# A change to a kernel

A Trainium2 kernel in raw Bass. Each change is traced through the code before it is run; then its result is given, and at the end why.

## The inputs

From the reference program:

~~~python
D_MODEL = 1024
BATCH = 1
SEQ = 512
DEPTH = 2
GRID_W = 64
CTX_LEN = 256
N_EVEN = (DEPTH + 1) // 2
N_ODD = DEPTH // 2
FOURIER_GROUPS = 4
FOURIER_DIM = 128
FOURIER_WIDTH = FOURIER_GROUPS * FOURIER_DIM
NA_HEADS = 8
NA_HEAD_DIM = 64
NA_WIDTH = NA_HEADS * NA_HEAD_DIM
NA_KH_MAX = 8
NA_KW = 16
AB_IN = FOURIER_WIDTH + 3 * NA_WIDTH
AB_OUT = FOURIER_WIDTH + NA_WIDTH
DIFF_HEADS = 8
DIFF_HEAD_DIM = 64
DIFF_V_DIM = 2 * DIFF_HEAD_DIM
DIFF_QK_WIDTH = DIFF_HEADS * 2 * DIFF_HEAD_DIM
DIFF_V_WIDTH = DIFF_HEADS * DIFF_V_DIM
ROPE_THETA = 10000.0
Q_BLOCK = 128
MLP_HIDDEN = 4 * D_MODEL
NORM_EPS = 1e-6
SUBLN_EPS = 1e-5
NEG_INF = -1e30
kernel_name = 'hybrid_fourier_natten_diffattn_dit'
_drawn_inputs = setup_inputs
def setup_inputs(seed: int = 0) -> dict:
    key = jax.random.key(seed)
    ks = jax.random.split(key, 22)
    D = D_MODEL
    def nrm(k, shape, scale):
        return jax.random.normal(k, shape, jnp.float32) * scale
    return {
        'x': nrm(ks[0], (BATCH, SEQ, D), 1.0),
        'c': nrm(ks[1], (BATCH, D), 1.0),
        'ctx': nrm(ks[2], (BATCH, CTX_LEN, D), 1.0),
        'c_ctx': nrm(ks[3], (D,), 1.0),
        'w_mod': nrm(ks[4], (DEPTH, D, 6 * D), 0.5 * D ** -0.5),
        'b_mod': nrm(ks[5], (DEPTH, 6 * D), 0.02),
        'norm_mix_g': 1.0 + nrm(ks[6], (DEPTH, D), 0.02),
        'norm_mlp_g': 1.0 + nrm(ks[7], (DEPTH, D), 0.02),
        'w_mlp_in': nrm(ks[8], (DEPTH, D, MLP_HIDDEN), D ** -0.5),
        'w_mlp_out': nrm(ks[9], (DEPTH, MLP_HIDDEN, D), MLP_HIDDEN ** -0.5),
        'w_in_ab': nrm(ks[10], (N_EVEN, D, AB_IN), D ** -0.5),
        'w_out_ab': nrm(ks[11], (N_EVEN, AB_OUT, D), AB_OUT ** -0.5),
        'na_rpb': nrm(ks[12], (N_EVEN, NA_HEADS, 2 * NA_KH_MAX - 1, 2 * NA_KW - 1), 0.1),
        'w_qkv_diff': nrm(ks[13], (N_ODD, D, 2 * DIFF_QK_WIDTH + DIFF_V_WIDTH), D ** -0.5),
        'w_out_diff': nrm(ks[14], (N_ODD, DIFF_V_WIDTH, D), DIFF_V_WIDTH ** -0.5),
        'diff_lq1': nrm(ks[15], (N_ODD, DIFF_HEAD_DIM), 0.1),
        'diff_lk1': nrm(ks[16], (N_ODD, DIFF_HEAD_DIM), 0.1),
        'diff_lq2': nrm(ks[17], (N_ODD, DIFF_HEAD_DIM), 0.1),
        'diff_lk2': nrm(ks[18], (N_ODD, DIFF_HEAD_DIM), 0.1),
        'diff_subln_g': 1.0 + nrm(ks[19], (N_ODD, DIFF_V_DIM), 0.02),
        'final_norm_g': 1.0 + nrm(ks[20], (D,), 0.02),
    }
def setup_inputs(seed=0):
    import zlib
    import numpy as np
    out = dict(_drawn_inputs(seed))
    spreads = {}
    factors = {'norm_mix_g': 8.0,
     'norm_mlp_g': 4.524,
     'na_rpb': 8.0,
     'diff_lq1': 6.785,
     'diff_lk1': 8.0,
     'diff_lq2': 7.208,
     'diff_lk2': 200.0,
     'diff_subln_g': 200.0,
     'final_norm_g': 25.963}
    for name, (base, spread) in spreads.items():
        noise = np.random.default_rng([zlib.crc32(name.encode()), seed]).standard_normal(out[name].shape)
        drawn = base * np.exp(spread * noise) if base else spread * noise
        out[name] = jnp.asarray(drawn.astype(out[name].dtype))
    for name, factor in factors.items():
        out[name] = (out[name] * factor).astype(out[name].dtype)
    return out
~~~

## The kernel

This version passes the check below. Parts that the changes do not touch are left out, as marked.

~~~python
from contextlib import ExitStack, contextmanager
import numpy as np
import concourse.bass as bass
from concourse import mybir
F32 = mybir.dt.float32
F32R = mybir.dt.float32r
ALU = mybir.AluOpType
ACT = mybir.ActivationFunctionType
AX = mybir.AxisListType
P = 128
D = 1024
KT = D // P
# ... lines 13 to 80 left out
def build(nc, t):
    ctx = ExitStack()
    with ctx:
# ... lines 84 to 152 left out
        t2h, t2l, t2f = (at(n, [P, 4, TOK // 2], dt, t2_at + o) for n, dt, o in
                         (("t2h", F32R, 0), ("t2l", F32R, half), ("t2f", F32, half)))
        t3h, t3l, t3f = (at(n, [P, 4, TOK // 2], dt, t3_at + o) for n, dt, o in
                         (("t3h", F32R, 0), ("t3l", F32R, half), ("t3f", F32, half)))
        t4h, t4l, t4f = (at(n, [P, 4, TOK // 2], dt, t4_at + o) for n, dt, o in
                         (("t4h", F32R, 0), ("t4l", F32R, half), ("t4f", F32, half)))
        t1f = at("t1f", [P, 4, TOK // 2], F32, scr + size(4, TOK))
# ... lines 160 to 262 left out
        tf_made = sem("tf_made")
        t_hi = sem("t_hi")
        t_lo = sem("t_lo")
# ... lines 266 to 293 left out
        dsteps = sem("dsteps")
# ... lines 295 to 398 left out
        EVEN = TOK // 2
# ... lines 400 to 441 left out
        H0, H1 = slice(0, EVEN), slice(EVEN, TOK)
        def quarter(b, q):
            i, tok = ((0, H1), (1, H1), (0, H0), (1, H0))[q]
# ... lines 445 to 456 left out
        def _(sp):
# ... lines 458 to 465 left out
            for dst, name in ((ident, "ident"), (lam_in, "lam"), (b_mod, "b_mod"), (gains, "gains"), (mask, "mask"),
                              (subg, "subln")):
                sp.dma_start(dst[:], t[name]).then_inc(consts_in, 16)
# ... lines 469 to 556 left out
                        load_unit(r + j)
                load_mod(cs[-1] + 1, range(4))
            for c in (8, 9):
                for k in range(4 if c == 8 else 0, 8, 2):
                    if c == 8 or k < 4:
                        load_unit(M0 + LAST_R + 4 + (k - 4 if c == 8 else 4 + k) // 2)
                    load_mod(c, (k, k + 1))
            for r in range(LAST_R + 8, LAST_R + 12):
                load_unit(M0 + r)
            sp.wait_ge(norm_rows, 6)
            sp.wait_ge(mod_done, PE_MODS + 10)
            sp.dma_start(cosb[:], t["cos"]).then_inc(table_in, 16)
            sp.dma_start(sinb[:], t["sin"]).then_inc(table_in, 16)
            for u in range(FIRST["k1"], FIRST["out1"]):
                load_unit(raw_of(u) + SLOTS)
            sp.wait_ge(kl1, 2)
            sp.dma_start(oneh[:], t["oneh"]).then_inc(oneh_in, 16)
            for u in range(FIRST["out1"], FIRST["mlp1"]):
                load_unit(raw_of(u) + SLOTS)
            sp.wait_ge(unit_done, FIRST["out1"] + 1)
            load_mod(10, range(4))
            for i in range(16):
                load_unit(raw_of(FIRST["mlp1"] + i) + SLOTS)
                if i in MOD_LATE:
                    load_mod(*MOD_LATE[i])
            with sp.Fori(1, HID_BLOCKS - 1) as b:
                for i in range(16):
                    load_unit_b(raw_of(FIRST["mlp1"] + i) + SLOTS, b)
            for i in range(16 - SLOTS):
                load_unit(raw_of(FIRST["mlp1"] + i) + SLOTS + 48)
            for k in range(KT):
                sp.wait_ge(out_made, k + 1)
                sp.dma_start(t["out"][:, k, 0:256], out_t[:, k, 0:256]).then_inc(out_stored, 16)
            for n, k in enumerate((0, 1, 5, 2, 3, 6, 4, 7)):
                if k < 5:
                    sp.wait_ge(out_made, KT + k + 1)
                else:
                    sp.wait_ge(out_pool, k - 4)
                sp.dma_start(t["out"][:, k, 256:LAT], out_t[:, k, 256:LAT]).then_inc(out_stored, 16)
            sp.wait_ge(out_stored, 32 * KT)
        @block.gpsimd
        def _(pool):
            def low(u, pieces=1, b=None):
                pool.wait_ge(hi_made, u + 1 if b is None else u + 1 + 16 * b)
                r, s = raw_of(u), u % SLOTS
                src = w_sum if r is None else raw[:, r % SLOTS]
                for p in range(pieces):
                    sl = slice(p * (1024 // pieces), (p + 1) * (1024 // pieces))
                    ins = nc.gpsimd.tensor_tensor(w_lo[:, s, sl], src[:, sl], w_hi[:, s, sl].bitcast(F32),
                                                  op=ALU.subtract)
                ins.then_inc(lo_made, 1)
            def lows(first, last, split=0):
                for u in range(first + AHEAD, last + AHEAD):
                    low(u, 4)
            def norm(i, nxt):
                if i:
                    low(nxt + AHEAD, 4)
                tok = part(i, 1)[3]
                for k in range(KT):
                    if i == 0 and k == 4:
                        low(nxt + AHEAD, 4)
                    if k == 0 or i == 0 and k == 4:
                        pool.wait_ge(h_made, step(i, 1, k))
                    pool.wait_ge(hh_made, step(i, 1, k) + 1)
                    nc.gpsimd.tensor_tensor(h_lo[:, k, tok], tmp_b[:, k % 2, tok], h_hi[:, k, tok].bitcast(F32),
                                            op=ALU.subtract).then_inc(h_made, 1)
            def first_mlp():
                def summed(dst, a, b, op):
                    for p in range(4):
                        sl = slice(256 * p, 256 * p + 256)
                        ins = nc.gpsimd.tensor_tensor(dst[:, sl], a[:, sl], b[:, sl], op=op)
                    ins.then_inc(w_sums, 1)
                for w in range(4, 8):
                    low(M0 + w, 4)
                for b in range(1, BLOCKS):
                    w, r, n = M0 + block_first(b), M0 + block_raw(b), 4 * (b - 1)
                    a11, a21, a12, a22 = (raw[:, (r + j) % SLOTS] for j in range(4))
                    def raw_here(j):
                        pool.wait_ge(raw_in[(r + j) % SLOTS], 16 * ((r + j) // SLOTS + 1))
                    def outer_sums():
                        raw_here(1)
                        raw_here(3)
                        if b == 1:
                            pool.wait_ge(t_lo, 2)
                        else:
                            pool.wait_ge(lo_made, M0 + block_first(b - 1) + 4)
                        summed(w_sum, a21, a22, ALU.add)
                        raw_here(0)
                        pool.wait_ge(w_sums, n + 1)
                        summed(a21, a11, a21, ALU.subtract)
                    if b < 7:
                        outer_sums()
                    low(w, 4)
                    pool.wait_ge(w_sums, n + 2)
                    pool.wait_ge(lo_made, w + 1)
                    summed(a11, w_sum, a11, ALU.subtract)
                    low(w + 1, 4)
                    raw_here(2)
                    pool.wait_ge(w_sums, n + 3)
                    pool.wait_ge(lo_made, w + 2)
                    summed(w_sum, a12, a11, ALU.subtract)
                    for j in range(2, 11 if b < 6 else 7):
                        low(w + j, 4)
                for w in range(8):
                    low(M0 + LAST_W + w, 4)
                for u in range(AHEAD):
                    low(M1 + u, 4)
            def mlp():
                u0 = FIRST["mlp1"] + AHEAD + 1
                with pool.Fori(0, HID_BLOCKS - 1) as b:
                    for i in range(16):
                        low(u0 + i, 4, b)
                for i in range(15 - AHEAD):
                    low(u0 + 48 + i, 4)
            for u in range(AHEAD):
                low(u, 4)
            norm(0, FIRST["f"])
            lows(FIRST["f"] + 1, FIRST["out0"] - 2)
            def bias_masked(hp):
                pool.wait_ge(bias_in[hp % 2], 32 * (hp // 2 + 1))
                for i in range(2):
                    bv = bias[:, hp % 2, i].rearrange("p v (c r) -> p v c r", r=ROWS)
                    for v in range(3):
                        ins = nc.gpsimd.tensor_tensor(bv[:, v], mask[:, v].unsqueeze(2).broadcast_to([P, 32, ROWS]),
                                                      bv[:, v], op=ALU.subtract)
                ins.then_inc(bias_ok, 1)
                pool.wait_ge(bias_ok, hp + 1)
            def bias_low(hp, v):
                for i in range(2):
                    pool.wait_ge(bh_made, 6 * hp + 2 * v + i + 1)
                    nc.gpsimd.tensor_tensor(bias_lo[:, hp % 2, i, v], bias[:, hp % 2, i, v], bias_hi[i][v][:].bitcast(F32),
                                            op=ALU.subtract).then_inc(bl_made, 1)
            def heads_low(hp):
                if hp == 1:
                    pool.wait_ge(unit_done, FIRST["out0"])
                pool.wait_ge(qh_made, hp + 1)
                nc.gpsimd.tensor_tensor(q_lo[hp][:], q0[:, hp], q_hi[hp][:].bitcast(F32), op=ALU.subtract).then_inc(ql_made, 1)
                pool.wait_ge(kh_made, hp + 1)
                nc.gpsimd.tensor_tensor(k_lo[hp][:], k0[:, hp], k_hi[hp][:].bitcast(F32), op=ALU.subtract).then_inc(kl_made, 1)
            def out_low(j):
                hp, sl = j // 3, slice(256 * (j % 3), 256 * (j % 3) + 256)
                pool.wait_ge(oh_made, j + 1)
                nc.gpsimd.tensor_tensor(o0_lo[:, hp, sl], o0_raw[j % 2][:], o0_hi[:, hp, sl].bitcast(F32),
                                        op=ALU.subtract).then_inc(ol_made, 1)
            heads_low(0)
            bias_masked(0)
            lows(FIRST["out0"] - 2, FIRST["out0"] - 1)
            for v in range(3):
                bias_low(0, v)
            lows(FIRST["out0"] - 1, FIRST["out0"])
            for hp in range(HPAIRS):
                more = hp + 1 < HPAIRS
                if more:
                    bias_masked(hp + 1)
                if hp:
                    out_low(3 * hp - 3)
                if more:
                    bias_low(hp + 1, 0)
                if hp:
                    out_low(3 * hp - 2)
                if more:
                    heads_low(hp + 1)
                    bias_low(hp + 1, 1)
                if hp:
                    out_low(3 * hp - 1)
                if more:
                    bias_low(hp + 1, 2)
# ... lines 724 to 779 left out
        def _(act):
# ... lines 781 to 798 left out
            def first_mlp():
                def turn_high(j, dst, src):
                    act.wait_ge(tf_made, (2, 3, 2, 4)[j])
                    nc.scalar.activation(dst, src, ACT.Copy).then_inc(t_hi, 1)
# ... lines 803 to 818 left out
                turn_high(0, h_hi[:, 0:4, H1], t1f[:])
                turn_high(1, t2h[:], t2f[:])
                turn_high(2, t3h[:], t3f[:])
                turn_high(3, t4h[:], t4f[:])
# ... lines 823 to 1010 left out
            for name, dst, scale in (("q0", q0, -1.0 / 8), ("k0", k0, 1.0)):
                for i in range(4):
# ... lines 1013 to 1015 left out
                    for bank, c0, n in even:
                        ins = nc.scalar.activation(dst[:, i, c0:c0 + n], ps[:, 2 * (u % 2) + bank, 0:n],
# ... lines 1018 to 1200 left out
        def _(dve):
            st = Steps(dve, dsteps)
            V = nc.vector
            tt = V.tensor_tensor
            def mod_step(c, k):
# ... lines 1206 to 1208 left out
                for v in range(vs):
                    if k == 0:
                        ins = V.tensor_scalar(mod_acc[:, v], w, cact[:, 0, v:v + 1], None, ALU.mult)
                    else:
                        dve.wait_ge(dsteps, st.n + 1 - vs)
                        ins = V.scalar_tensor_tensor(out=mod_acc[:, v], in0=w, scalar=cact[:, k, v:v + 1],
                                                     in1=mod_acc[:, v], op0=ALU.mult, op1=ALU.add)
# ... lines 1216 to 1219 left out
                if k == KT - 1:
                    st.wait(V.tensor_copy(acc_hi[:, 0:vs], mod_acc[:, 0:vs]))
                    tt(acc_lo[:, 0:vs], mod_acc[:, 0:vs], acc_hi[:, 0:vs].bitcast(F32), op=ALU.subtract).then_inc(mod_summed, 1)
            def early_steps(m, ks):
                acc = early_acc[m % 2]
                for k in ks:
                    dve.wait_ge(big_in[2][k // 4], mod_slot(m)[1])
                    for v in range(2):
                        if k == 0:
                            ins = V.tensor_scalar(acc[:, v], mod_w[2][:, k], cact[:, 0, v:v + 1], None, ALU.mult)
                        else:
                            dve.wait_ge(dsteps, st.n - 1)
                            ins = V.scalar_tensor_tensor(out=acc[:, v], in0=mod_w[2][:, k], scalar=cact[:, k, v:v + 1],
                                                         in1=acc[:, v], op0=ALU.mult, op1=ALU.add)
# ... lines 1234 to 1238 left out
            def early_split(m):
                st.wait(V.tensor_copy(acc_hi[:], early_acc[m % 2][:]))
                tt(early_lo[m % 2][:], early_acc[m % 2][:], acc_hi[:].bitcast(F32), op=ALU.subtract).then_inc(mod_summed, 1)
# ... lines 1242 to 1247 left out
            def extract(m, bank, buf, vs):
                idb = ident[:].unsqueeze(1).broadcast_to([P, 4, P])
                acc = buf[:].rearrange("p v (c q) -> p v c q", c=4)
                for v in range(vs):
                    ins = tt(acc[:, v], ps[:, bank + v].rearrange("p (c q) -> p c q", c=4), idb, op=ALU.mult)
# ... lines 1253 to 1255 left out
                st.wait(V.tensor_reduce(modr[:, 0:vs], acc[:, 0:vs], AX.X, ALU.add))
                for v in range(vs):
                    ins = tt(mods[:, m, v], modr[:, v], b_mod[:, m], op=ALU.add)
                ins.then_inc(mod_done, 1)
            def scales(i, halves=(0, 1)):
                m = 12 * (i // 2) + 2 * (1 + 3 * (i % 2))
                vs = 2 if i < 3 else 1
                for a in halves:
                    dve.wait_ge(mod_done, (2 + 2 * a, PE_MODS, PE_MODS + 10, PE_MODS + 10)[i])
                    st.wait(V.scalar_tensor_tensor(out=gs[:, i, 0:vs, 4 * a:4 * a + 4], in0=mods[:, m + a, 0:vs, :], scalar=1.0,
                                                   in1=gains[:, i, 4 * a:4 * a + 4].unsqueeze(1).broadcast_to([P, vs, 4]),
                                                   op0=ALU.add, op1=ALU.mult))
            def sum_squares(i, m):
# ... lines 1269 to 1272 left out
                else:
                    dve.wait_ge(sq_summed, WHOLE[i] + m)
                    tt(ssum[:, 0:n], ssum[:, 0:n], tmp_b[:, m % 2, 0:n], op=ALU.add).then_inc(sq_summed, 1)
            def sum_part(i, m, j):
# ... lines 1277 to 1281 left out
                tt(ssum[:, tok], ssum[:, tok], tmp_b[:, m % 2, tok], op=ALU.add).then_inc(sqp_summed[j], 1)
# ... lines 1283 to 1289 left out
            def add_part(i, m, j):
# ... lines 1291 to 1298 left out
                V.scalar_tensor_tensor(out=x[:, m, cols], in0=ps[:, 2 * (u % 2) + j, 0:width(cols)],
                                       scalar=gate((i - 1) // 2, 2 if i % 2 else 5, v, m), in1=x[:, m, cols],
                                       op0=ALU.mult, op1=ALU.add).then_inc(x_added if j else first_added, 1)
# ... lines 1302 to 1309 left out
            def h_low(i, k):
# ... lines 1311 to 1314 left out
                V.scalar_tensor_tensor(out=h_lo[:, k, tok], in0=tmp_a[:, k % 2, tok], scalar=gate(i // 2, 3 * (i % 2), v, k),
                                       in1=h_hi[:, k, tok].bitcast(F32), op0=ALU.add, op1=ALU.subtract).then_inc(h_made, 1)
# ... lines 1317 to 1338 left out
                h_low(i, 0)
                add_part(i, 6, 1)
                t_part(i, 0, 2)
                h_low(i, 1)
                sum_part(i, 6, 1)
                t_part(i, 0, 3)
                h_low(i, 2)
                add_part(i, 7, 1)
                t_part(i, 0, 4)
                h_low(i, 3)
                sum_part(i, 7, 1)
                t_part(i, 0, 5)
                h_low(i, 4)
                t_part(i, 0, 6)
                h_low(i, 5)
                norm_root(i, 1)
                t_part(i, 0, 7)
                h_low(i, 6)
                h_low(i, 7)
                for k in range(KT):
                    t_part(i, 1, k)
            def first_norm(half):
                ks = range(4 * half, 4 * half + 4)
                for k in ks:
                    t_part(0, 0, k)
                    if k > ks[0]:
                        h_low(0, k - 1)
                h_low(0, ks[-1])
                for k in ks:
                    t_part(0, 1, k)
            def result(j, k):
                cols = part(4, j)[2]
                V.scalar_tensor_tensor(out=out_t[:, k, cols], in0=xl[:, k, cols], scalar=gains[:, 4, k:k + 1],
                                       in1=ps[:, 6 + j, 0:width(cols)], op0=ALU.mult, op1=ALU.mult).then_inc(out_made, 1)
            def last_tail():
                tail(4)
                sum_part(4, 5, 1)
                dve.wait_ge(lo_made, UNITS)
                dve.wait_ge(norm_rows, 9)
                for m in (6, 7):
                    for k in range(3 * m - 18, 3 * m - 15):
                        result(0, k)
                    add_part(4, m, 1)
                    if m < KT - 1:
                        sum_part(4, m, 1)
                norm_root(4, 1)
                for k in (6, 7):
                    result(0, k)
                dve.wait_ge(norm_rows, 10)
                dve.wait_ge(rows_copied, 1)
                for k in range(5):
                    result(1, k)
            def add_x(layer, units, par, i, m, count):
                dve.wait_ge(unit_done, units)
                add_pieces(layer, par, i, m, count)
            def add_pieces(layer, par, i, m, count):
                if not isinstance(count, int) or count:
                    dve.wait_ge(x_added, count)
                pieces = [(xl[:, i], 0, 0, slice(0, LAT))]
                if layer == 0:
                    pieces = [(xl[:, i, 0:EVEN], 0, 0, slice(0, EVEN)), (xl[:, i, EVEN:LAT], 0, 1, slice(0, LAT - EVEN)),
                              (xc[:, i], 1, 1, slice(LAT - EVEN, EVEN))]
                for x, v, bank, cols in pieces:
                    ins = V.scalar_tensor_tensor(out=x, in0=ps[:, 2 * par + bank, cols], scalar=gate(layer, m, v, i),
                                                 in1=x, op0=ALU.mult, op1=ALU.add)
                ins.then_inc(x_added, 1)
            def hidden(b, i):
                a, n = ha(1, b, i), LAT
                dve.wait_ge(relu_made, a + 1)
                if i >= 2:
                    dve.wait_ge(hid_made, a - 1)
                ins = tt(tmp_b[:, i % 2, 0:n], tmp_a[:, i % 2, 0:n], tmp_a[:, i % 2, 0:n], op=ALU.mult)
                ins.then_inc(relu_used, 1)
                dve.wait_ge(relu_used, a + 1)
                st.wait(V.tensor_copy(hid_hi[:, i, 0:n], tmp_b[:, i % 2, 0:n]))
                tt(hid_lo[:, i, 0:n], tmp_b[:, i % 2, 0:n], hid_hi[:, i, 0:n].bitcast(F32),
                   op=ALU.subtract).then_inc(hid_made, 1)
            def first_mlp():
                def turn_low(j, lo, src, hi):
                    dve.wait_ge(t_hi, j + 1)
# ... lines 1419 to 1433 stand in the diff
                def first_low(i):
# ... lines 1435 to 1441 stand in the diff
                for i in range(3):
                    first_low(i)
# ... lines 1444 to 1452 stand in the diff
                    for j in (0, 1, 3):
                        dve.wait_ge(raw_in[(r + j) % SLOTS], 16 * ((r + j) // SLOTS + 1))
                    dve.wait_ge(lo_made, M0 + block_first(b - 1) + 4)
                    tt(w_sum[:], a21, a22, op=ALU.add).then_inc(w_sums, 1)
                    dve.wait_ge(w_sums, n + 1)
                    tt(a21, a11, a21, op=ALU.subtract).then_inc(w_sums, 1)
                def add_tile(b, m):
                    w = M0 + block_first(b) + (7 if b else 4) + m // 2
                    if m % 2:
                        dve.wait_ge(unit_done, w + 1)
                    else:
                        dve.wait_ge(tile_done, 4 * b + m // 2 + 1)
                    add_pieces(0, 2 + m % 2, m, 5, xa(0, b, m))
                def steps(c, ks):
# ... lines 1467 to 1482 stand in the diff
                        dve.wait_ge(unit_done, M0 + block_first(b) + p + 1)
                        dve.wait_ge(s_copied, 3 * (b - 1) + (3, 2, 1)[q])
                        if q < 2 and b < 7:
                            dve.wait_ge(x_added, xa(0, min(b, 6) - 1, 7) + 1)
                        elif q < 2:
                            dve.wait_ge(hq_made, 4 * b)
                        tt(quarter_ps(b, q), part_ps(b, side), quarter(b, q)[2], op=ALU.add).then_inc(s_added, 1)
                    def low(q):
                        hi, lo, _ = quarter(b, q)
                        dve.wait_ge(hq_hi, 4 * b + q + 1)
                        tt(lo, quarter_ps(b, q), hi.bitcast(F32), op=ALU.subtract).then_inc(hq_made, 1)
                    early = 4 if b < 5 else 6
                    steps(c, range(early))
                    joined(1, 3, 0)
                    steps(c, range(early, early + 1))
                    low(0)
                    joined(0, 4, 1)
                    steps(c, range(early + 1, early + 2))
                    if b == 6:
                        outer_sums(7)
                    low(1)
                    if b == 6:
                        extract_late(c, 4)
                    joined(1, 5, 2)
                    low(2)
                    low(3)
                    if b < 5:
                        for m in range(8):
                            add_tile(b, m)
                            if m < 2:
                                steps(c, range(6 + m, 7 + m))
                            if m == 4:
                                extract_late(c, 0)
                    elif b == 5:
                        add_tile(b, 0)
                        add_tile(b, 1)
                        extract_late(c, 0)
                        for m in range(2, 6):
                            steps(c + 1, range(2 * m - 4, 2 * m - 2))
                            add_tile(b, m)
                        add_tile(b, 6)
                        extract_late(c + 1, 0)
                        add_tile(b, 7)
                for m in range(4):
                    add_x(0, M0 + LAST_W + m + 1, (M0 + LAST_W + m) % 2, m, 5, ADDED[2] + m)
                    if m == 0:
                        extract_late(7, 4)
                        steps(8, range(4))
                    elif m == 1:
                        steps(8, range(4, 8))
                    elif m == 2:
                        extract_late(8, 4)
                        steps(9, range(6))
                    if m:
                        sum_squares(2, m - 1)
                steps(9, range(6, 8))
            def mlp():
                u0 = FIRST["mlp1"]
                def blk(b, first, last):
                    for i in range(12 if last else 16):
                        u = u0 + i
                        if i < 8:
                            hidden(b, i)
                        else:
                            if first and i in (8, 12):
                                dve.wait_ge(mod_done, PE_MODS + i // 4 + 9)
                            add_x(1, u + 16 * b + 1, u % 2, i - 8, 5, xa(1, b, i - 8))
                            if last and i > 8:
                                sum_squares(4, i - 9)
                        if first:
                            if 2 <= i < 6:
                                mod_step(10, 2 * i - 4)
                                mod_step(10, 2 * i - 3)
                            elif i == 7:
                                extract_late(10, 6)
                            elif i in (8, 9):
                                for k in range(4 * i - 32, 4 * i - 28):
                                    mod_step(11, k)
                            elif i == 10:
                                extract_late(11, 6)
# ... lines 1563 to 1574 left out
            st.wait(V.tensor_scalar(ctmp[:], ctmp[:], 1.0, None, ALU.add))
            st.wait(V.reciprocal(ctmp[:], ctmp[:]))
            st.wait(tt(cact[:], cond[:], ctmp[:], op=ALU.mult))
            V.tensor_copy(cact_wide[:, :, 0:2], cact[:]).then_inc(cact_ok, 1)
            def half_add(m):
                dve.wait_ge(half_turned, half_index(m) + 1)
                c = chunk_of(m)
                tt(mods[:, c], ps[:, mod_banks(m)[1], 0:8].rearrange("p (c v) -> p v c", v=2),
                   b_mod[:, c].unsqueeze(1).broadcast_to([P, 2, 4]), op=ALU.add).then_inc(mod_done, 1)
            dve.wait_ge(x_in, 32)
            tt(ssum[:, 0:LAT], xl[:, 0], xl[:, 0], op=ALU.mult).then_inc(sq_made, 1)
            tt(ssum[:, LAT:TOK], xc[:, 0], xc[:, 0], op=ALU.mult).then_inc(sq_summed, 1)
# ... lines 1587 to 1590 left out
            tt(lam_t[0:HD, 0:2], lam[:, :, 0], lam[:, :, 1], op=ALU.mult).then_inc(lam_ok, 1)
            V.tensor_reduce(group_sum[:], ident[:].rearrange("p (g v) -> p v g", g=4)[:, 0:2], AX.X, ALU.add).then_inc(group_ok, 1)
# ... lines 1593 to 1611 left out
            def f_low(i):
                u = FIRST["f"] + i
                dve.wait_ge(f_hi_s, i + 1)
                for bank, c0, n, cols in f_parts(i):
                    ins = tt(cols(f_lo), f_ps(i, bank, c0, n), cols(f_hi).bitcast(F32), op=ALU.subtract)
# ... lines 1617 to 1625 left out
            tt(dft_lo[:], dft_raw[:], dft_hi[:].bitcast(F32), op=ALU.subtract).then_inc(dft_lo_s, 1)
# ... lines 1627 to 1637 left out
            for m in range(4):
                dve.wait_ge(u_hi_s, m + 1)
                tt(u_pair(u_lo, 4 + m // 2, m % 2), ps[:, V_BANK[m]], u_pair(u_hi, 4 + m // 2, m % 2).bitcast(F32),
                   op=ALU.subtract).then_inc(u_lo_s, 1)
            for p in range(5):
                if p < 4:
# ... lines 1644 to 1646 left out
                    for e in range(2):
                        tt(u_pair(u_sum, 2 * half + e, g), u_pair(u_sum, 2 * half + 1, g), ps[:, V_BANK[(5 + 2 * p) % 6]],
                           op=ALU.subtract if e else ALU.add).then_inc(u_sum_s, 1)
                if p:
                    g, half = fold(p - 1)
                    for e in range(2):
                        dve.wait_ge(u_hi_s, 3 + 2 * p + e)
                        tt(u_pair(u_lo, 2 * half + e, g), u_pair(u_sum, 2 * half + e, g),
                           u_pair(u_hi, 2 * half + e, g).bitcast(F32), op=ALU.subtract).then_inc(u_lo_s, 1)
            scales(1)
            for g in range(2):
                dve.wait_ge(y_hi_s, 1 + g)
                sl = slice(2 * g, 2 * g + 2)
                tt(y_lo[:, sl, LAT:TOK], ps[:, 4 + g].rearrange("p (g c) -> p g c", g=2),
                   y_hi[:, sl, LAT:TOK].bitcast(F32), op=ALU.subtract).then_inc(y_lo_s, 1)
            for e in range(2):
                for g in range(4):
                    dve.wait_ge(y_hi_s, 3 + 4 * e + (g | 1))
                    tt(y_half(y_lo, g, e), y_ps(g, e), y_half(y_hi, g, e).bitcast(F32),
# ... lines 1666 to 1681 left out
            def out_scaled(j):
                dve.wait_ge(rows_out, j + 1)
                tt(o0_raw[j % 2][:], ps[:, 6 + j % 2, 0:256], o0_raw[j % 2][:], op=ALU.mult).then_inc(od_made, 1)
# ... lines 1685 to 1711 left out
            for i in range(16):
                u = FIRST["k1"] + i
                src = ps[:, 2 * (i % 3), 0:LAT]
                dst = k1[:, i, 0:LAT] if i < 8 else q1[:, i - 8]
# ... lines 1716 to 1722 left out
                st.wait(tt(dst, rt[:, 1], rt[:, 2], op=ALU.add))
# ... lines 1724 to 1741 left out
            def combine(n):
                d = 29 + 2 * (n % 3)
                V.scalar_tensor_tensor(out=aprob[:, n % 3, 0], in0=aprob[:, n % 3, 1], scalar=stat[:, d:d + 1],
                                       in1=aprob[:, n % 3, 0], op0=ALU.mult, op1=ALU.add).then_inc(a1, 1)
# ... lines 1746 to 1763 left out
            def head_scales(g):
# ... lines 1765 to 1767 left out
                tt(sub_rl[:, g], sub_r[:, 1, g], sub_rh[:, g].bitcast(F32), op=ALU.subtract).then_inc(sub_rec, 1)
            head_scales(0)
            for h in range(HEADS + 1):
                if h == 5:
                    head_scales(1)
                if h < HEADS:
# ... lines 1774 to 1776 left out
                    tt(sub_x[:, h % 2], o_raw[:, h], ps[:, 4 + h % 2], op=ALU.mult).then_inc(sub_t, 1)
# ... lines 1778 to 1792 left out
        def _(pe):
# ... lines 1794 to 1939 left out
            def first_mlp():
# ... lines 1941 to 1943 left out
                def second(b, before_tile):
                    for n in range(4):
# ... lines 1946 to 1948 left out
                        for m, c in ((0, 1), (1, 1), (0, 0), (1, 0)) if n == 0 else ((0, 0), (0, 1), (1, 0), (1, 1)):
# ... lines 1950 to 1952 left out
                            for k in range(4):
# ... lines 1954 to 1958 left out
                                cols = (H0, H1)[c]
# ... lines 1960 to 1974 left out
                operands = (lambda k: (h_hi[:, k, H0], h_lo[:, k, H0]), lambda k: (h_hi[:, k, H1], h_lo[:, k, H1]),
                            lambda k: (t2h[:, k], t2l[:, k]), lambda k: (h_hi[:, 4 + k, H1], h_lo[:, 4 + k, H1]),
                            lambda k: (t3h[:, k], t3l[:, k]), lambda k: (h_hi[:, 4 + k, H0], h_lo[:, 4 + k, H0]),
# ... lines 1978 to 1993 left out
                for b in range(1, BLOCKS):
# ... lines 1995 to 1998 left out
                    for p in range(7):
                        if b == 1 and p in (1, 2, 4, 6):
                            pe.wait_ge(t_lo, {1: 1, 2: 2, 4: 3, 6: 4}[p])
# ... lines 2002 to 2543 left out
~~~

## The check

Each version is built for the chip and then run in the instruction-level simulator with its race detector on. The run must end, and the outputs must be finite and agree with the reference within bounds. A version can fail by a data race, a semaphore race, a deadlock, NaN or inf, wrong values, a read of memory that it has not written, or a refusal by the build. The simulator fills memory that was never written with NaN and refuses most reads of bytes that still belong to an earlier tile.

## Change 1, to the kernel above

~~~diff
--- before.py
+++ after.py
@@ -1419,15 +1419,15 @@
                     tt(lo, src, hi.bitcast(F32), op=ALU.subtract).then_inc(t_lo, 1)
                 def half_f(j, i, tok):
                     return (h_lo if i else h_hi)[:, 4 * j:4 * j + 4, tok].bitcast(F32)
-                def difference(dst, spare, j0, tok0, j1, tok1):
+                def differ(dst, spare, j0, tok0, j1, tok1):
                     tt(dst, half_f(j0, 0, tok0), half_f(j1, 0, tok1), op=ALU.subtract).then_inc(dsteps, 1)
                     st.n = st.n + 1
                     st.wait(tt(spare, half_f(j0, 1, tok0), half_f(j1, 1, tok1), op=ALU.subtract))
-                    tt(dst, dst, spare, op=ALU.add).then_inc(tf_made, 1)
+                def join(dst, other):
+                    tt(dst, dst, other, op=ALU.add).then_inc(tf_made, 1)
                 def less(dst, src, n, j, tok):
                     dve.wait_ge(tf_made, n)
                     st.wait(tt(dst, half_f(j, 0, tok), src, op=ALU.subtract))
-                    tt(dst, dst, half_f(j, 1, tok), op=ALU.add).then_inc(tf_made, 1)
                 def first_square(i):
                     dve.wait_ge(relu0_made, i + 1)
                     tt(hidl_f[:, i], hidl_f[:, i], hidl_f[:, i], op=ALU.mult).then_inc(sq0_made, 1)
@@ -1435,7 +1435,8 @@
                     dve.wait_ge(hq_hi, i + 1)
                     tt(hidl[:, i], hidl_f[:, i], hidh[:, i].bitcast(F32), op=ALU.subtract).then_inc(hq_made, 1)
                 dve.wait_ge(h_made, step(1, 1, KT - 1) + 1)
-                difference(t1f[:], t4f[:], 0, H1, 0, H0)
+                differ(t1f[:], t4f[:], 0, H1, 0, H0)
+                join(t1f[:], t4f[:])
                 first_square(0)
                 first_square(1)
                 first_square(2)
@@ -1444,9 +1445,7 @@
                 first_square(3)
                 first_low(3)
                 dve.wait_ge(tf_made, 1)
-                difference(t3f[:], t4f[:], 1, H1, 0, H1)
-                less(t2f[:], t1f[:], 1, 1, H1)
-                less(t4f[:], t2f[:], 3, 1, H0)
+                differ(t3f[:], t4f[:], 1, H1, 0, H1)
                 def outer_sums(b):
                     r, n = M0 + block_raw(b), 4 * (b - 1)
                     a11, a21, _, a22 = (raw[:, (r + j) % SLOTS] for j in range(4))
@@ -1467,16 +1466,22 @@
                     for k in ks:
                         mod_step(c, k)
                 add_tile(0, 0)
+                join(t3f[:], t4f[:])
+                add_tile(0, 1)
+                less(t2f[:], t1f[:], 1, 1, H1)
+                join(t2f[:], half_f(1, 1, H1))
+                add_tile(0, 2)
                 turn_low(0, h_lo[:, 0:4, H1], t1f[:], h_hi[:, 0:4, H1])
+                add_tile(0, 3)
                 turn_low(1, t2l[:], t2f[:], t2h[:])
-                add_tile(0, 1)
-                add_tile(0, 2)
+                add_tile(0, 4)
+                less(t4f[:], t2f[:], 3, 1, H0)
+                add_tile(0, 5)
+                join(t4f[:], half_f(1, 1, H0))
                 turn_low(2, t3l[:], t3f[:], t3h[:])
-                add_tile(0, 3)
-                add_tile(0, 4)
+                add_tile(0, 6)
+                add_tile(0, 7)
                 turn_low(3, t4l[:], t4f[:], t4h[:])
-                for m in range(5, 8):
-                    add_tile(0, m)
                 for b in range(1, BLOCKS):
                     c = MOD_OF[b][0]
                     def joined(side, p, q):
~~~

### Trace

1. Hunks in order.
 - Hunk 1: `difference` becomes `differ` (writes `dst` and `spare`, counts on `dsteps`, no `tf_made`) plus `join` (adds, increments `tf_made`). `less` loses its closing add and its increment.
 - Hunk 2: t1 is `differ` followed at once by `join`.
 - Hunk 3: only `differ(t3f, t4f)` stays ahead of the block-0 tiles; both `less` calls leave.
 - Hunk 4: `join` t3, `less`/`join` t2, `less`/`join` t4, the four `turn_low` calls and the eight `add_tile(0, m)` are interleaved anew. Semaphores touched: `tf_made`, `t_hi`, `t_lo`, `x_added`, `dsteps`, and `tile_done` and `unit_done` in `add_tile`. Buffers, apart from those of `add_tile`: t1f, t2f/t2h/t2l, t3f/t3h/t3l, t4f/t4h/t4l, `h_hi`, `h_lo`.

2. Count of `tf_made`. Before: t1 gives 1, t3 gives 2, t2 gives 3, t4 gives 4. After: `join(t1f, t4f)` gives 1, `join(t3f, t4f)` gives 2, `join(t2f, half_f(1, 1, H1))` gives 3, `join(t4f, half_f(1, 1, H0))` gives 4. ScalarE waits `(2, 3, 2, 4)[j]` in `turn_high`. The same value still means the same buffer is complete, and only VectorE increments it in the printed lines. The count closes.

3. Arithmetic of the split helpers. `differ` does hi minus hi into `dst`, lo minus lo into `spare`, and `join` adds them, as before. For t2, `less` does hi minus t1f and `join` adds `half_f(1, 1, H1)`, which is `h_lo[:, 4:8, H1]`, the old final addend. For t4, the addend `half_f(1, 1, H0)` is the old `half_f(1, 1, H0)` as well. Operands are float32 SBUF views, legal for VectorE, and `h_made` was waited at the top. The formulas agree if their inputs hold the same bytes; that is tested in step 6.

4. Does the spare t4f collide across the new gap?
 - `differ(t1f, t4f)` writes t4f, `join` reads it and raises `tf_made` to 1; `dve.wait_ge(tf_made, 1)` precedes the second `differ`.
 - That one's two writes pass through `dsteps` and `st.wait`; `add_tile(0, 0)` touches x and PSUM only; `join(t3f, t4f)` then reads t4f.
 - `less(t4f, t2f, 3, ...)` overwrites t4f after `tf_made` is 3, so the t3 join (value 2) has completed.
 This closes at `dve.wait_ge(tf_made, n)`.

5. Deadlock through `t_lo`? The first-phase products of block 1 wait `t_lo` at 1, 2, 3, 4 for p = 1, 2, 4, 6. `add_tile(0, m)` waits on units `M0 + block_first(0) + 4 + m // 2`, the second phase of block 0, so the unit numbers place those tiles before the block 1 products. `turn_low(0)` now follows `add_tile(0, 2)`, `turn_low(1)` follows `add_tile(0, 3)`, and `turn_low(3)` follows `add_tile(0, 7)`. ScalarE's `turn_high` order 0, 1, 2, 3 needs `tf_made` 2, 3, 2, 4, each issued before the corresponding `turn_low`: join t2 precedes `turn_low(1)`, join t4 precedes `turn_low(2)`. No cycle appears. The body of `second` is left out, but the unit numbering shows no dependence of block 0 on `t_lo`.

6. Who owns the bytes of t2f when t4 is formed? The layout line is `(("t2h", F32R, 0), ("t2l", F32R, half), ("t2f", F32, half))`. t2l and t2f both stand at `t2_at + half`, with the same shape [P, 4, TOK // 2]. So `turn_low(1, t2l[:], t2f[:], t2h[:])`, which runs `tt(lo, src, hi.bitcast(F32), op=ALU.subtract)`, is an in-place write: t2f becomes the small residual t2f − t2h.
 - Old order: `less(t4f[:], t2f[:], 3, 1, H0)` ran well before `turn_low(1, ...)`, so it read the full t2.
 - New order: `turn_low(1, ...)`, `add_tile(0, 4)`, then `less(t4f[:], t2f[:], 3, 1, H0)`. The read of t2f comes after its bytes were replaced by t2l.
 The formula in step 3 is therefore fed the wrong operand: t4 = h − residual, roughly the whole t2 in error. That t4 feeds product p = 6 of every block from 1.

7. Is that new read ordered after the new write? The writer `turn_low(1)` increments `t_lo`. Waits standing between it and the reader:
 - `add_tile(0, 4)` (m even) waits `tile_done` at 4·0 + 2 + 1 = 3, a TensorE count, and then `x_added` at `xa(0, 0, 4)`. From `xa(0, min(b, 6) - 1, 7) + 1`, used as the count after tile 7, `xa(0, 0, 4)` is the count before tile 4, that is after `add_tile(0, 3)`. `add_tile(0, 3)` is issued ahead of `turn_low(1)`, so it proves nothing about it.
 - `less` waits `tf_made` at 3, raised by the t2 `join`, which also precedes `turn_low(1)`; `turn_low(1)` itself already required it through `t_hi` 2.
 No VectorE wait on `t_lo` lies between them. Pool's `pool.wait_ge(t_lo, 2)` leads to `w_sums`, not to these waits.

8. Does the VectorE queue supply the order instead? The Trainium skill's VectorE page warns that the pipeline drain is not a data-visibility fence and that a same-engine read after write calls for a semaphore; it also measured that one intervening operation removed the stale read on silicon. Here the three pieces of `add_tile(0, 4)` intervene, so the chip would probably read the residual. The check, though, is a race detector working from waits. The kernel guards same-engine pairs even across intervening instructions: `hidden` waits `hid_made` at `a - 1` for a tmp_b slot used two tiles earlier, and `early_steps` waits `st.n - 1` with another instruction between. The write of t2l and the read of t2f are thus an unordered pair on the same bytes.

9. Remaining places.
 - t1f: `less(t2f, t1f, ...)` precedes `turn_low(0)`, which writes `h_lo[:, 0:4, H1]` and not t1f; Pool's first `w_sum` write still waits `t_lo` 2, after all reads of t1f.
 - t3: `turn_low(2)` reads t3f and overwrites it in place, with no later reader of t3f.
 - t4: `turn_low(3)` is last and in place likewise.
 - `h_hi[:, 4:8]` and `h_lo[:, 4:8]` are read later than before; the printed operand lists only read them, and no printed overwrite falls there at that point.

10. Ranking. The single fault is `less(t4f, t2f, ...)` placed behind `turn_low(1, t2l, t2f, t2h)` on shared bytes. It has two faces: an unordered read after write, met the moment the read executes, and wrong t4 values, met only at the final comparison. The detector face comes first. If same-engine order were credited to the queue, the same fault would end as wrong values. The forecast is a data race on the t2l/t2f bytes.

Verdict before the run: it fails with a data race (chance of passing: 3 in 100).

### Result

The version failed with a data race.

~~~text
RaceCondition: Single-core race (core 0)
READ(t2f_98) without proper synchronization with prior op WRITE(t2l_97) which is DVE instruction #428, but this READ is only synchronized with DVE instructions through #427.
Prior Instruction I-5422 : DVE TensorTensor wait:S[t_hi]>=2 out=[dt.float32r@t2l_97_set:[[1536, 128], [1, 1536]]] in=[dt.float32@t2f_98_set:[[1536, 128], [1, 1536]], dt.float32@t2h_96_set:[[1536, 128], [1, 1536]]] op=AluOpType.subtract  update:S[t_lo]++1
Current Instruction I-5429 : DVE TensorTensor wait:S[tf_made]>=3 out=[dt.float32@t4f_104_set:[[1536, 128], [1, 1536]]] in=[dt.float32@h_51_set+6144:[[12288, 128], [1536, 4], [1, 384]], dt.float32@t2f_98_set:[[1536, 128], [1, 1536]]] op=AluOpType.subtract  update:S[dsteps]++1
~~~

## Trying a fix

Steps 6 and 7 found it: DVE instruction #428, `turn_low(1)`, writes t2l_97 over t2f_98's bytes, and the read in `less(t4f[:], t2f[:], 3, 1, H0)` is ordered only through #427. Issuing that `less` before `turn_low(1)` cures race and value; a wait alone would still feed it the residual.

~~~diff
--- before.py
+++ after.py
@@ -1474,7 +1474,7 @@
                 turn_low(0, h_lo[:, 0:4, H1], t1f[:], h_hi[:, 0:4, H1])
                 add_tile(0, 3)
+                less(t4f[:], t2f[:], 3, 1, H0)
                 turn_low(1, t2l[:], t2f[:], t2h[:])
                 add_tile(0, 4)
-                less(t4f[:], t2f[:], 3, 1, H0)
                 add_tile(0, 5)
                 join(t4f[:], half_f(1, 1, H0))
~~~

`less` now reads the full t2f after `tf_made` 3, and its `st.wait` completes that read before `turn_low(1)` overwrites the bytes. The t3 join has finished with t4f by then. No count changes, and the t4 join stays behind `add_tile(0, 5)`. The remaining risk is a later fault in the new interleaving, for instance in ScalarE or TensorE lines left out, that the race hid; the printed counts show none. Chance of passing: 90 in 100.

The patched version passed the check.

The run confirms that the moved `less` removes the race and that no second fault fails the check; the patched version was not run on a chip. The patch cures the fault: t4 is formed from the full t2. It gives up only the place of one subtraction behind `add_tile(0, 4)`. Moving `turn_low(1)` behind `less` would be another place to mend. The body of `st.wait`, on which the forecast leans, is left out.

## Why change 1 failed

The deciding rule comes from the message: a read needs synchronization with the earlier write of its bytes even on one engine. The Trainium skill's VectorE page likewise does not let the drain stand for a semaphore. Before the change, both `less` calls preceded every `turn_low`.

A chip would likely be harmed (not run): with three VectorE instructions in the gap, the read would likely take the residual, and t4 would be wrong.

The trace in hindsight. The cause was reached. Steps 6 and 7 decided it, and step 7's account of `add_tile(0, 3)` agrees with the message. Recounted: `tile_done` 4·0 + 2 + 1 = 3, `tf_made` 1, 2, 3, 4, three pieces per layer-0 tile. Step 4's "touches x and PSUM only" passes over the `gate(...)` scalar that `add_pieces` also reads. Step 5's "`add_tile(0, m)` waits on units" holds for odd m only; for even m the code waits `tile_done`, as step 7 has it. Step 5 rested partly on the left-out body of `second`; the patched version, which keeps the order of tiles and `turn_low` calls that step 5 traced, ran to its end. Step 6's "p = 6" rests on a left-out operand line together with the `t_lo` 4 wait. The result bears out step 8's reading, which step 10 hedged, that the detector does not credit the VectorE queue's order for this pair, even with three instructions between. The wrong values of step 6 were never seen in a run, since the race ended the first one and the patch removed their source.

To carry over. When a change moves a read of a buffer past a high/low split, compare the byte offsets of the split's output and its source: an in-place split leaves only the residual. A reader that needs the full value must be done before the split writes; a reader of the residual needs a wait that covers that write, or, where both run on one engine, that wait or an explicit drain between them.
